# A change to a kernel

A Trainium2 kernel in Tile. Each change is traced through the code before it is run; then its result is given, and at the end why.

## The inputs

From the reference program:

~~~python
D_MODEL = 2048
BATCH = 1
SEQ = 512
DEPTH = 1
DEC_BATCH = 8
DEC_SEQ = 1
PAST_LEN = 2048
PAGE_SIZE = 128
HEAD_DIM = 128
N_MIX_HEADS = D_MODEL // HEAD_DIM
SB_HEADS = N_MIX_HEADS // 2
GDN_HEADS = N_MIX_HEADS - SB_HEADS
SB_WIDTH = SB_HEADS * HEAD_DIM
GDN_WIDTH = GDN_HEADS * HEAD_DIM
MIX_WIDTH = SB_WIDTH + GDN_WIDTH
SB_BLOCK = 128
SB_SCALE = HEAD_DIM ** -0.5
SB_LOGIT_BIAS_INIT = -8.0
GDN_CONV = 4
GDN_CONV_CH = 3 * GDN_WIDTH
GDN_CHUNK = 64
D_FF = ((8 * D_MODEL // 3 + 127) // 128) * 128
FFN_CONV = 3
PLE_DIM = 256
EPS = 1e-6
O_SB_Q = 0
O_SB_K = O_SB_Q + SB_WIDTH
O_SB_V = O_SB_K + SB_WIDTH
O_GDN_QKV = O_SB_V + SB_WIDTH
O_GDN_Z = O_GDN_QKV + GDN_CONV_CH
O_GDN_A = O_GDN_Z + GDN_WIDTH
O_GDN_B = O_GDN_A + GDN_HEADS
IN_COLS = O_GDN_B + GDN_HEADS
kernel_name = 'hymba_stickbreak_gdn_convffn_step'
_first_inputs = setup_inputs
_narrow_inputs = setup_inputs
~~~

The reference program's inputs, by name, type and shape:

~~~text
x_prompt: float32 [1, 512, 2048]
x_sample: float32 [8, 1, 2048]
cache_sb_k: float32 [1, 160, 128, 8, 128]
cache_sb_v: float32 [1, 160, 128, 8, 128]
page_table: int32 [8, 16]
state_gdn_conv: float32 [1, 8, 3, 3072]
state_gdn_rec: float32 [1, 8, 8, 128, 128]
state_ffn_conv: float32 [1, 8, 2, 5504]
p_prompt: float32 [1, 1, 512, 256]
p_sample: float32 [1, 8, 1, 256]
attn_norm: float32 [1, 2048]
w_in: float32 [1, 2048, 7184]
sb_logit_bias: float32 [1, 8]
sb_out_norm: float32 [1, 128]
gdn_conv_w: float32 [1, 4, 3072]
gdn_a_log: float32 [1, 8]
gdn_dt_bias: float32 [1, 8]
gdn_out_norm: float32 [1, 128]
w_out: float32 [1, 2048, 2048]
ffn_norm: float32 [1, 2048]
w_ffn_gate: float32 [1, 2048, 5504]
w_ffn_up: float32 [1, 2048, 5504]
ffn_conv_w: float32 [1, 3, 5504]
w_ffn_down: float32 [1, 5504, 2048]
ple_norm: float32 [1, 2048]
w_ple_gate: float32 [1, 2048, 2048]
w_ple_proj: float32 [1, 256, 2048]
final_norm: float32 [2048]
~~~

## The kernel

This version passes the check below. Parts that the changes do not touch are left out, as marked.

~~~python
import collections
import contextlib
import numpy as np
import concourse.bass as bass
import concourse.tile as tile
from concourse import mybir
F32 = mybir.dt.float32
F32R = mybir.dt.float32r
I32 = mybir.dt.int32
AF = mybir.ActivationFunctionType
ALU = mybir.AluOpType
AX = mybir.AxisListType
PSUM = bass.MemoryType.PSUM
DRAM = bass.MemoryType.DRAM
P = 128
D = 2048
T = 512
B = 8
TOK = T + B
HALF = TOK // 2
H = 8
HD = 128
KC = D // P
FF = 5504
FC = FF // P
FGROUPS = [9, 9, 9, 8, 8]
PAST = 2048
PAGE = 128
NPAGE = PAST // PAGE
DC = 4
NDC = HD // DC
SCALE = HD ** -0.5
EPS = 1e-6
NEG = -1e30
LATE = 30000
WB = (2, 2, 3)
VSPLIT = 4
AFTER = 2
MXB = 7
KK = 9.0
G_Q, G_KT, G_V, G_P, G_S, G_O = 9.0, 2.6, 19.5, 3.2, 3.2, 8.0
S_Z, S_Z2, S_L, S_PI, S_E, S_N = 1.9, 1.95, 11.0, 2.6, 4.5, 3.2
I_L = 3.2
SBC = 5
LSET = ()
IH = 1
EARLY = 3000
PPT = 12
SQ = [4]
PARTS = [[0, 1, 2, 3] + list(range(8, 16)), [4, 5, 6, 7]]
CST = ["ident", "upper", "tri", "carry", "mbias", "seld", "selg", "maskb", "ra", "rb"]
CSTW = [128, 128, 128, 128, 128, 32, 64, 8, 128, 128]
CSTO = {n: sum(CSTW[:i]) for i, n in enumerate(CST)}
VEC = ["attn", "ffn", "ple", "final", "sbn", "gdnn", "sbb", "sbbd", "alog", "dt", "alogp", "dtp", "gcw", "fcw"]
VECW = [16, 16, 16, 16, 1, 1, 8, 2, 8, 8, 1, 1, 96, 129]
VECO = {n: sum(VECW[:i]) for i, n in enumerate(VEC)}
def constants():
    i = np.arange(P)
    c = {}
    c["ident"] = np.eye(P)
    c["upper"] = i[:, None] <= i[None, :]
    c["slow"] = i[:, None] > i[None, :]
    c["tri"] = i[:, None] >= i[None, :]
    bh, r = i // 4, i % 4
    c["carry"] = (bh[:, None] == bh[None, :]) & (r[:, None] < r[None, :])
    c["mbias"] = np.where(i[:, None] < i[None, :], 0.0, NEG)
    s = np.zeros((P, 4, 8))
    s[i, (i // 4) % 4, i // 16] = 1
    c["seld"] = s.reshape(P, 32)
    c["selg"] = (i % 64)[:, None] == np.arange(64)[None, :]
    c["maskb"] = ((i % 64) // 8)[:, None] == np.arange(8)[None, :]
    ra = np.zeros((P, P))
    rb = np.zeros((P, P))
    for o in (0, 16):
        ra[o + i % 8, i] = 1
        rb[o + 8 + i % 8, i] = 1
    c["ra"], c["rb"] = ra, rb
    return np.ascontiguousarray(np.concatenate([np.asarray(c[n], np.float32) for n in CST + ["slow"]], axis=1))
def program(tc, i, o):
    nc = tc.nc
    V, S, G, PE = nc.vector, nc.scalar, nc.gpsimd, nc.tensor
    stack = {"left": [], "right": []}
    def pool(name, bufs, side="left", **kw):
        p = tc.tile_pool(name=name, bufs=bufs, side=side, reuse_waits="tile", **kw)
        e = p.__enter__()
        stack[side].append(p)
        return e
    def close(side="left", n=1):
        for _ in range(n):
            stack[side].pop().__exit__(None, None, None)
    dram = tc.tile_pool(name="scr", bufs=1, space=DRAM)
# ... lines 92 to 98 left out
    def mmt(name):
        return mp.tile([P, 2, 512], F32, name=name, tag="mm")
    def pst(name, tag="ps", bufs=1):
        return ps_pool.tile([P, 512], F32, name=name, tag=tag, bufs=bufs)
    flip = [0]
    def psr(name):
        flip[0] ^= 1
        return pst(name, f"rec{flip[0]}")
    cst = cp.tile([P, sum(CSTW)], F32, name="cst")
    vec = cp.tile([P, sum(VECW)], F32, name="vec")
    eps = cp.tile([P, 1], F32, name="eps")
    epsq = cp.tile([P, 1], F32, name="epsq")
    zero = cp.tile([P, 1], F32, name="zero")
    warm = cp.tile([P, 1], F32, name="warm")
    ones = cp.tile([P, P], F32, name="ones")
    slowr = cp.tile([P, P], F32R, name="slowr")
    def C(n):
        return ones if n == "ones" else cst[:, CSTO[n]:CSTO[n] + CSTW[CST.index(n)]]
    def VC(n, k=0, w=1):
        return vec[:, VECO[n] + k:VECO[n] + k + w]
    V.memset(eps, EPS)
    V.memset(epsq, 128.0 * EPS)
    V.memset(zero, 0.0)
    V.memset(ones, 1.0)
    def pv(t):
        return t[:, :, 0:256]
    def sv(t):
        return t[:, :, 256:260]
    def two(t):
        return t.rearrange("p (a c) -> p a c", a=2)
    def n4(t):
        return t.rearrange("p (n c) -> p n c", n=4)
    def q260(t):
        return t.rearrange("p (a c) -> p a c", a=2)
    class later:
        def __init__(self, by):
            self.by = by
        def __enter__(self):
            tc.cur_priority = tc.cur_priority + self.by
        def __exit__(self, *a):
            tc.cur_priority = tc.cur_priority - self.by
    def act_tiles(k):
        hi = ap_.tile([P, TOK], F32R, name=f"ah{k}")
        lo = ap_.tile([P, TOK], F32R, name=f"al{k}")
        return hi, lo
    def split_scaled(src, w, hi, lo):
        S.activation(hi, src, AF.Copy, scale=w)
        V.scalar_tensor_tensor(lo, src, w, hi.bitcast(F32), op0=ALU.mult, op1=ALU.subtract)
    def split(src, hi, lo):
        S.copy(hi, src)
        V.tensor_tensor(lo, src, hi.bitcast(F32), op=ALU.subtract)
    lanes = {}
    clock = [0.0]
    last_mm = [None]
    def spawn(lane, chain):
        lanes.setdefault(lane, [0.0, collections.deque()])[1].append(chain)
    def advance(lane):
        try:
            lane[0] = clock[0] + next(lane[1][0])
        except StopIteration:
            lane[1].popleft()
    def tick(us):
        clock[0] += us
        for lane in lanes.values():
            while lane[1] and lane[0] <= clock[0]:
                advance(lane)
    def drain(*names):
        for n in names:
            while n in lanes and lanes[n][1]:
                advance(lanes[n])
    def mmq(out, lhsT, rhs, start=True, stop=True):
        with tc.issue_after(last_mm[0]):
            return PE.matmul(out, lhsT=lhsT, rhs=rhs, start=start, stop=stop)
    def trq(out, x):
        with tc.issue_after(last_mm[0]):
            return PE.transpose(out, x, C("ident"))
    def load_logexp():
        return S.add_instruction(mybir.InstLoadActFuncSet(name=nc.get_next_instruction_name(), act_func_set_id=6,
                                                          engine=mybir.EngineType.Activation, ins=[], outs=[]))
    evacs = []
    last_wl = [None]
    def weights(src, n, cols=P, after=None, eng=None, pool=None):
        w = wp.tile([P, 8, P], F32, name="w", bufs=WB[0])[:, :n, :cols]
        wh = (pool or wp).tile([P, 8, P], F32R, name="wh", bufs=4 if pool else WB[1])[:, :n, :cols]
        wl = wp.tile([P, 8, P], F32R, name="wl", bufs=WB[2])[:, :n, :cols]
        nc.sync.dma_start(w, src)
        with contextlib.ExitStack() as st:
            if after is not None:
                st.enter_context(tc.issue_after(after))
            S.copy(wh, w)
        last_wl[0] = (eng or V).tensor_tensor(wl, w, wh.bitcast(F32), op=ALU.subtract).ins
        return wh, wl
    def products(srcs, units, acts, cols=P, eng=None, pool=None):
        pss = [mmt("mm") for _ in srcs]
        nk = len(acts)
        after = evacs[-2] if len(evacs) > 2 else None
        k = 0
        for u in units:
            ws = [weights(src[:, k:k + u], u, cols, after, eng, pool) for src in srcs]
            for kk in range(u):
                for ps, w in zip(pss, ws):
                    mm3(ps[:cols], w[0][:, kk, :], w[1][:, kk, :], acts[k], k == 0, k == nk - 1)
                k += 1
                tick(0.65 * len(pss))
        return pss
    def mm3(ps, wh, wl, act, first, last):
        hi, lo = act
        for n, (a, b) in enumerate(((wh, hi), (wh, lo), (wl, hi))):
            for hf in range(2):
                last_mm[0] = PE.matmul(ps[:, hf, 0:HALF], lhsT=a, rhs=b[:, hf * HALF:(hf + 1) * HALF],
                                       start=(first and n == 0), stop=(last and n == 2)).ins
    def product(src, units, acts, cols=P):
        return products([src], units, acts, cols)[0]
    def add_square(acc, src, first):
        if first:
            S.activation(acc, src, AF.Square)
        else:
            t = tp.tile([P, TOK], F32, name="sqt", bufs=SQ[0])
            S.activation(t, src, AF.Square)
            V.tensor_tensor(acc, acc, t, op=ALU.add)
    def rstd_of(parts, rp):
        v = tp.tile([P, TOK], F32, name="var", bufs=1)
        r = rp.tile([P, TOK], F32, name="rb", bufs=1)
        t = tp.tile([P, TOK], F32, name="sd", bufs=1)
# ... lines 223 to 234 left out
    acc = tp.tile([P, TOK], F32, name="acc", bufs=1)
    ppd = [dp.tile([P, TOK], F32, name=f"ppd{m}") for m in range(KC)]
    p_act = []
    def load_p(k):
        xr = tp.tile([P, TOK], F32, name="pr")
        nc.sync.dma_start(xr, i["p"][k])
        hi = tp.tile([P, TOK], F32R, name=f"ph{k}", bufs=1)
        lo = tp.tile([P, TOK], F32R, name=f"pl{k}", bufs=1)
        split(xr, hi, lo)
        p_act.append((hi, lo))
    xrs, sqs = [], [acc]
    def load_x(n):
        for k in range(len(xrs), len(xrs) + n):
            xr = tp.tile([P, TOK], F32, name=f"xr{k}", bufs=1)
# ... lines 249 to 253 left out
            else:
                t = tp.tile([P, TOK], F32, name=f"sq{k}", bufs=1)
# ... lines 256 to 258 left out
    def w_pp(j, lo=0, hi=8):
        return weights(i["w_pp"][j][:, lo:hi], hi - lo, eng=G if j else V)
    ppts = []
    def project(m, wh, wl, c):
# ... lines 263 to 265 left out
        t = tp.tile([P, TOK], F32, name="ppt", bufs=PPT)
        if m % 2 and m < 12:
            V.tensor_copy(q260(t), ps[:, :, 0:HALF])
        else:
# ... lines 270 to 291 left out
    slow = tp.tile([P, P], F32, name="slow", bufs=1)
# ... lines 293 to 310 left out
    def w_in(m):
        return product(i["w_in"][m], (8, 8), x_act)
# ... lines 313 to 315 left out
    dpool = pool("dec", 1, "right")
    gdnp = pool("gdn", 2, "right")
    tp = gdnp
    hpool = pool("query", 1)
    qs = [dpool.tile([P, 4, B], F32, name=f"qs{g}") for g in range(2)]
    ks = dpool.tile([P, H, B], F32, name="ks")
    vs = dpool.tile([P, H, B], F32, name="vs")
    mix_s = [cp.tile([P, w, B], F32, name=f"mix_s{w}_{j}") for j, w in enumerate((4, 4, 8))]
    mixd = [dp.tile([P, T], F32, name=f"mixd{k}") for k in range(2 * H)]
    pt = dpool.tile([P, 4], I32, name="pt")
    idx = dpool.tile([P, 2, NDC, 4], I32, name="idx")
# ... lines 327 to 331 left out
    def gather(src, g, dc):
        t = dpool.tile([P, 4, DC * PAGE], F32, name="kv", bufs=2)
        for pg in range(4):
            G.indirect_dma_start(out=t[:, pg], out_offset=None, in_=src,
                                 in_offset=bass.IndirectOffsetOnAxis(ap=idx[:, g, dc, pg:pg + 1], axis=0))
        return t.rearrange("p g (d t) -> p g d t", d=DC)
    def pstd(name):
        return pst(name, "dec")
    a2s = [None, None]
    def decode_k(g):
        if True:
            with later(-EARLY):
                qr = dpool.tile([P, P], F32, name="qr")
# ... lines 345 to 348 left out
                qd = dpool.tile([P, P], F32, name="qd")
                S.copy(qd, pq[:, :P])
            a2 = [dpool.tile([P, 4, PAGE], F32, name=f"dacc{j}") for j in range(2)]
# ... lines 352 to 368 left out
            inc = dpool.tile([P, 8 * PAGE], F32, name="inc", tag="junk")[:, :T]
# ... lines 370 to 372 left out
            nb = dpool.tile([P, 1], F32, name="nb")
# ... lines 374 to 378 left out
    def decode_v(g, lo=0, hi=NDC):
        if True:
            if lo == 0:
                ovs[g] = dpool.tile([P, P], F32, name="ov")
            A, ov = a2s[g], ovs[g]
            for dc in range(lo, hi):
                with later(LATE):
                    vt = gather(i["cv"], g, dc)
                    for d in range(DC):
                        junk = n4(dpool.tile([P, 8 * PAGE], F32, name="junk")[:, :4 * PAGE])
# ... lines 389 to 394 left out
            of = dpool.tile([P, 32], F32, name="os")
            S.copy(of, po[:, :32])
            sq = dpool.tile([P, 32], F32, name="sqs")
# ... lines 398 to 403 left out
    OFF = [0, 512, 896, 1152]
    def evac_nat(ps, nat, smp):
        e = S.copy(two(nat), pv(ps))
        evacs.append(e.ins)
        S.copy(smp.rearrange("p (a b) -> p a b", a=2), sv(ps))
        return e
    last_evac = [None]
    qd_ = [dp.tile([P, T], F32, name=f"qd{h}") for h in range(H)]
    def queries(h, ps, q):
        evac_nat(ps, q, qs[h // 4][:, h % 4])
        nc.sync.dma_start(qd_[h], q)
    for h in range(4):
        queries(h, first[h] if h < 2 else w_in(h), hpool.tile([P, T], F32, name="q", bufs=3))
    wab = hpool.tile([P, KC, 16], F32, name="wab")
    nc.sync.dma_start(wab, i["w_ab"])
    wabs = hpool.tile([P, KC, 32], F32R, name="wabs")
# ... lines 420 to 422 left out
    for k in range(KC):
        for j, w in ((0, 32), (1, 16)):
            for hf in range(2):
                PE.matmul(ps[:w, hf, 0:HALF], lhsT=wabs[:, k, 0:w], rhs=x_act[k][j][:, hf * HALF:(hf + 1) * HALF],
                          start=(k + j == 0), stop=(k == KC - 1 and j == 1))
    ab = hpool.tile([P, TOK], F32, name="ab")[:32]
    S.copy(q260(ab), ps[:32, :, 0:HALF])
    abs_ = dpool.tile([32, 8], F32, name="abs")
# ... lines 431 to 435 left out
    abt = dpool.tile([P, 4, 2, 16], F32, name="abt")
    S.copy(abt.rearrange("p n a h -> p (n a h)"), pab[:, :P])
    V.tensor_tensor(abt[:, :, 0], abt[:, :, 0], abt[:, :, 1], op=ALU.add)
    def gates(a_in, b_in, alog, dt, shape, nm):
        g = dpool.tile([P] + shape, F32, name=f"{nm}g")
        be = dpool.tile([P] + shape, F32, name=f"{nm}b")
        t = dpool.tile([P] + shape, F32, name=f"{nm}t")
        ea = dpool.tile([P] + shape, F32, name=f"{nm}e")
# ... lines 444 to 460 left out
    eg = dpool.tile([P, 3, 4, 8], F32, name="eg")
    S.activation(eg.rearrange("p a n h -> p (a n h)"), pg[:, :96], AF.Exp)
    neg = dpool.tile([P, 4, 8], F32, name="neg")
    V.tensor_scalar(neg, eg[:, 0], -1.0, None, op0=ALU.mult)
    decode_k(0)
    close()
    sbp = pool("sb", 1, "right")
    hpool = pool("gdnk", 1)
    ipool = pool("inv", 1)
    ed = [dp.tile([P, T], F32, name=f"ed{h}") for h in range(H)]
    Es = []
    gs = [hpool.tile([P, 4, H], F32R, name=f"gs{j}") for j in range(2)]
    split(gt, *gs)
    def decays(h):
        mgs = []
        for j in range(2):
            mg = hpool.tile([P, T], F32R, name=f"mg{j}")
            if j:
                for n in range(4):
                    S.activation(n4(mg)[:, n], C("upper"), AF.Copy, scale=gs[1].bitcast(F32)[:, n, h:h + 1])
            else:
                V.tensor_tensor(n4(mg), C("upper").unsqueeze(1).broadcast_to([P, 4, P]),
                                gs[0].bitcast(F32)[:, :, h].unsqueeze(2).broadcast_to([P, 4, P]), op=ALU.mult)
            mgs.append(mg)
        yield 3.0
        pd = psr("pd")
        for j in range(2):
            mmq(pd, slowr, mgs[j], j == 0, j == 1)
        E = hpool.tile([P, T], F32, name="E", bufs=3)
        S.activation(E, pd, AF.Exp)
        V.tensor_tensor(n4(E), n4(E), C("upper").unsqueeze(1).broadcast_to([P, 4, P]), op=ALU.mult)
        nc.sync.dma_start(ed[h], E)
        Es.append(E)
    for h in range(2):
        spawn("d", decays(h))
    drain("d")
    ghist = dpool.tile([P, 24, B, 3], F32, name="ghist")
    nc.sync.dma_start(ghist, i["gconv"])
    gcp = dpool.tile([P, 24, 3], F32, name="gcp")
    cs = dpool.tile([P, 3, B, H], F32, name="cs")
    def conv(ps, rs, cw, hist, width, nm):
        hw = width - 1
        cb = tp.tile([P, hw + T + B * width], F32, name=f"cb{nm}")
        samp = cb[:, hw + T:].rearrange("p (b f) -> p b f", f=width)
        G.memset(cb[:, 0:hw], 0.0)
        cur = samp[:, :, hw].rearrange("p (a b) -> p a b", a=2)
        if rs is None:
            evacs.append(S.copy(two(cb[:, hw:hw + T]), pv(ps)).ins)
            S.copy(cur, sv(ps))
        else:
            V.tensor_tensor(two(cb[:, hw:hw + T]), pv(ps), pv(q260(rs)), op=ALU.mult)
            V.tensor_tensor(cur, sv(ps), sv(q260(rs)), op=ALU.mult)
        S.copy(samp[:, :, 0:hw], hist)
        L = T + B * width
        y = tp.tile([P, L], F32, name=f"y{nm}")
        S.activation(y, cb[:, 0:L], AF.Copy, scale=cw[:, 0:1])
        for j in range(1, width):
            V.scalar_tensor_tensor(y, cb[:, j:j + L], cw[:, j:j + 1], y, op0=ALU.mult, op1=ALU.add)
        return cb, samp, y, y[:, T:].rearrange("p (b f) -> p b f", f=width)[:, :, width - 1]
    def gdn_conv(part, h, nm, cpool):
        m = part * H + h
        ps = w_in(24 + m)
        cb, samp, y, ys = conv(ps, None, VC("gcw", 4 * m, 4), ghist[:, m], 4, "g")
        S.copy(gcp[:, m], cb[:, T:T + 3])
        S.copy(ghist[:, m], samp[:, :, 1:4])
        c = cpool.tile([P, T], F32, name=nm, bufs=1 if nm == "gv" else 2)
        S.activation(c, y[:, 0:T], AF.Silu)
        S.activation(cs[:, part, :, h], ys, AF.Silu)
        return c
    def square_sums(c):
        sq = dpool.tile([P, T], F32, name="sqn", tag="sqh")
        S.activation(sq, c, AF.Square)
        pn = pst("pn")
        for n in range(4):
            mmq(pn[:, n:n + 1], sq[:, P * n:P * n + P], C("ones")[:, 0:1])
        return pn[:, 0:4]
    zs = dpool.tile([P, H, B], F32, name="zs")
    kd = [dp.tile([P, T], F32, name=f"kd{h}") for h in range(H)]
    ld = [dp.tile([P, 8, P], F32, name=f"ld{h}") for h in range(H // 2)]
    blk = ipool.tile([P, 32, 32], F32, name="blk", tag="i0")
    ssk = dpool.tile([P, 4, H], F32, name="ssk")
    bk = dpool.tile([P, 4, H], F32, name="bk")
    def k_chain(h, k, t0):
        nc.sync.dma_start(kd[h], k)
        yield max(0.0, t0 + KK - clock[0])
        pk = pst("pk")
        for n in range(4):
            kn = k[:, P * n:P * n + P]
            mmq(pk[:, P * n:P * n + P], kn, kn)
        jk = hpool.tile([P, 4, P], F32, name="jk")
        for n in range(4):
            V.scalar_tensor_tensor(jk[:, n], n4(pk)[:, n], 1.0, C("ident"), op0=ALU.mult, op1=ALU.mult, accum_out=ssk[:, n, h:h + 1])
        V.scalar_tensor_tensor(bk[:, :, h], ssk[:, :, h], EPS, bt[:, :, h], op0=ALU.add, op1=ALU.mult)
        V.reciprocal(bk[:, :, h], bk[:, :, h])
        L = hpool.tile([P, T], F32, name="L", bufs=2)
        for n in range(4):
            V.scalar_tensor_tensor(n4(L)[:, n], n4(pk)[:, n], bk[:, n, h:h + 1], n4(Es[h])[:, n], op0=ALU.mult, op1=ALU.mult)
        lh = ld[h // 2][:, 4 * (h % 2):4 * (h % 2) + 4]
        nc.sync.dma_start(lh, n4(L))
        for j in range(4):
            nc.sync.dma_start(blk[32 * j + 4 * h:32 * j + 4 * h + 4],
                              lh[32 * j:32 * j + 32, :, 32 * j:32 * j + 32].rearrange("s n c -> n s c"))
    for h in range(H):
        if h + 2 < H:
            spawn("d", decays(h + 2))
        spawn("k", k_chain(h, gdn_conv(1, h, "gk", hpool), clock[0]))
    drain("d", "k")
    X = ipool.tile([P, 32, 32], F32, name="X", tag="i1")
    XT = ipool.tile([P, 32, 32], F32, name="XT", tag="i2")
    tb = ipool.tile([P, 256], F32, name="tb", tag="i3")
    G.memset(X, 0.0)
    for r in range(32):
        G.memset(X[:, r, r:r + 1], 1.0)
    for j in range(31):
        nr, ncol = 31 - j, j + 1
# ... lines 576 to 583 left out
    xd = dp.tile([P, 32, 32], F32, name="xd")
    xtd = dp.tile([P, 32, 32], F32, name="xtd")
# ... lines 586 to 590 left out
    for n in range(2):
        M = ipool.tile([P, 2, 8, 64], F32, name=f"mlow{n}")
        zt1 = ipool.tile([P, 8, 128], F32, name=f"zt1{n}")
        TT = ipool.tile([P, 8, P], F32, name=f"TT{n}")
        for t in (M, zt1, TT):
            G.memset(t, 0.0)
        isets.append((M, zt1[:, :, 0:64], zt1[:, :, 64:128], TT))
    def four(nm, f, alloc=None):
        ps = (alloc or pst)(nm)
        for n in range(4):
            f(n4(ps)[:, n], n)
        return ps
    td = [dp.tile([P, 8, P], F32, name=f"td{h}") for h in range(H // 2)]
    def invert(hp):
        M, ZF, T1, TT = isets[hp % 2]
        M32, M64, Z2 = M[:, 0], M[0:64, 1], M[64:128, 1]
        for j in range(4):
            a, b = 32 * j, 32 * j + 32
            src = slice(32 * j + 8 * hp, 32 * j + 8 * hp + 8)
            c = a % 64
            nc.sync.dma_start(T1[a:b, :, c:c + 32], xd[src].rearrange("n r c -> r n c"))
            nc.sync.dma_start(TT[a:b, :, a:b], xtd[src].rearrange("n r c -> r n c"))
        lh = ld[hp]
        for a in (0, 64):
            nc.sync.dma_start(M32[a:a + 32, :, a // 2:a // 2 + 32], lh[a:a + 32, :, a + 32:a + 64])
        nc.sync.dma_start(M64, lh[0:64, :, 64:128])
        def level(nm, lhsT, rhs, w, rows=P):
            ps = pst(nm, "rec1")
            for n in range(8):
                mmq(ps[:rows, w * n:w * n + w], lhsT(n), rhs(n))
            return ps[:, :8 * w].rearrange("p (n c) -> p n c", n=8)
        yield I_L
        pz = level("pz1", lambda n: M32[:, n], lambda n: T1[:, n, 0:32], 32, 64)
        for a in (0, 32):
            V.tensor_copy(ZF[2 * a + 32:2 * a + 64, :, a:a + 32], pz[a:a + 32])
        yield I_L
        pp = level("pp", lambda n: TT[:, n, 0:64], lambda n: ZF[:, n, 0:32], 32, 64)
        V.tensor_scalar(T1[32:64, :, 0:32], pp[32:64], -1.0, None, op0=ALU.mult)
        yield I_L
        pt_ = level("ppt", lambda n: ZF[:, n], lambda n: TT[:, n].rearrange("p (a b c) -> p a b c", a=2, b=2)[:, :, 1], 64, 64)
        for a in (0, 32):
            V.tensor_scalar(TT[2 * a:2 * a + 32, :, 2 * a + 32:2 * a + 64], pt_[a:a + 32, :, a:a + 32], -1.0, None, op0=ALU.mult)
        yield I_L
        pz = level("pz2", lambda n: M64[:, n], lambda n: T1[0:64, n], 64, 64)
        S.copy(Z2, pz[0:64])
        yield I_L
        pq = level("pq2", lambda n: Z2[:, n], lambda n: TT[64:128, n, 64:128], 64, 64)
        V.tensor_scalar(TT[0:64, :, 64:128], pq[0:64], -1.0, None, op0=ALU.mult)
        nc.sync.dma_start(td[hp], TT)
    def gate_z(h):
        pz = w_in(48 + h)
        zt = qpool.tile([P, T], F32, name="zt", bufs=2)
        evacs.append(S.activation(two(zt), pv(pz), AF.Silu).ins)
        S.activation(zs[:, h].rearrange("p (a b) -> p a b", a=2), sv(pz), AF.Silu)
        return zt
    def psb(name):
        flip[0] ^= 1
        return pst(name, ("ps", "rec0")[flip[0]])
    def head_norm(po, w, dst):
        osb = sbp.tile([P, 640], F32, name="osb")[:, :T]
        S.copy(osb, po)
        sq = dpool.tile([P, T], F32, name="sqh")
        S.activation(sq, po, AF.Square)
        yield S_N
        pn = psb("pn")
        mmq(pn, C("ones"), sq)
        S.activation(sq, pn, AF.Ln, bias=eps, scale=1.0 / HD)
        S.activation(sq, sq, AF.Exp, scale=-0.5)
        V.scalar_tensor_tensor(osb, osb, w, sq, op0=ALU.mult, op1=ALU.mult)
        nc.sync.dma_start(dst, osb)
    def sb_head(h):
        qT = sbp.tile([P, T], F32, name="q", bufs=2)
        nc.sync.dma_start(qT, qd_[h])
        ps = w_in(H + h)
        kT = sbp.tile([P, T], F32, name="kT", bufs=2)
        evac_nat(ps, kT, ks[:, h])
        nc.sync.dma_start(o["kp"][h], kT)
        vT = sbp.tile([P, T], F32, name="vT")
        spawn("sb", sb_chain(h, qT, kT, vT, clock[0]))
        ps = w_in(2 * H + h)
        last_evac[0] = evac_nat(ps, vT, vs[:, h])
        nc.sync.dma_start(o["vp"][h], vT)
    def sb_chain(h, qT, kT, vT, t0):
        if h == 4:
            drain("gdn0")
        mb = sbp.tile([P, P], F32, name="mb")
        S.activation(mb, C("mbias"), AF.Identity, bias=VC("sbb", h))
        z = sbp.tile([P, 1280], F32, name="z")
        for j in range(4):
            w = T - P * j
            if j % 2 == 0:
                yield S_Z2 if j else max(0.0, t0 + S_Z - clock[0])
            pz = psb("pz")
            mmq(pz[:, :w], kT[:, P * j:P * j + P], qT[:, P * j:])
            V.scalar_tensor_tensor(z[:, OFF[j]:OFF[j] + P], pz[:, :P], SCALE, mb, op0=ALU.mult, op1=ALU.add)
            if j < 3:
                S.activation(z[:, OFF[j] + P:OFF[j] + w], pz[:, P:w], AF.Identity, bias=VC("sbb", h), scale=SCALE)
        l = sbp.tile([P, 1280], F32, name="l")
        ab = S.activation(l, z, AF.Abs)
        if h in LSET:
            with tc.issue_after(ab.ins):
                ab = load_logexp()
        with tc.issue_after(ab.ins):
            S.activation(l, l, AF.Exp, scale=-1.0)
        S.activation(l, l, AF.Ln, bias=1.0)
        V.scalar_tensor_tensor(l, z, 0.0, l, op0=ALU.max, op1=ALU.add)
        sm = sbp.tile([P, 640], F32, name="sm", tag="osb")
        s1, s0 = sm[:, 0:256], sm[:, 256:640]
        S.copy(s1[:, 0:P], l[:, OFF[2]:OFF[2] + P])
        S.copy(s0[:, 0:P], l[:, OFF[1]:OFF[1] + P])
        V.tensor_tensor(s1[:, P:], l[:, OFF[2] + P:OFF[2] + 256], l[:, OFF[3]:], op=ALU.add)
        V.tensor_tensor(s0[:, P:], l[:, OFF[1] + P:OFF[1] + 384], s1, op=ALU.add)
        rest = [s0, s1, l[:, OFF[3]:]]
        yield max(S_L, t0 + 10.4 + S_Z - clock[0])
        pvt = psb("pvt")
        for j in range(4):
            trq(pvt[:, P * j:P * j + P], vT[:, P * j:P * j + P])
        v = sbp.tile([P, T], F32, name="vtok")
        S.copy(v, pvt)
        for j in (3, 2, 1, 0):
            w = T - P * j
            lj = l[:, OFF[j]:OFF[j] + w]
            if j % 2:
                yield S_PI
            pi = psb("pi")
            mmq(pi[:, :w], C("tri"), lj, True, j == 3)
            if j < 3:
                mmq(pi[:, P:w], C("ones"), rest[j], False, True)
            zj = z[:, OFF[j]:OFF[j] + w]
            V.tensor_tensor(zj, zj, pi[:, :w], op=ALU.subtract)
        S.activation(z, z, AF.Exp)
        yield S_E
        po = psb("po")
        for j in range(4):
            w = T - P * j
            mmq(po[:, P * j:], v[:, P * j:P * j + P], z[:, OFF[j]:OFF[j] + w], j == 0, j == 3)
        yield from head_norm(po, VC("sbn"), mixd[h])
    for h in range(4):
        queries(4 + h, w_in(4 + h), sbp.tile([P, T], F32, name="q", bufs=2))
        sb_head(h)
        if h == 0:
            with tc.issue_after(last_evac[0].ins):
                S.activation(ssk, ssk, AF.Ln, bias=eps)
                S.activation(ssk, ssk, AF.Exp, scale=0.5)
        if h == IH:
            for hp in range(4):
                spawn(f"inv{hp % 2}", invert(hp))
    decode_k(1)
    decode_v(1, 0, VSPLIT)
    drain("inv0", "inv1")
    close()
    qpool = pool("gdnq", 1)
    hpool = pool("gdnh", 1)
    def rsqrt4(pl, x):
        seed = pl.tile([P, 4], I32, name="seed")
        y = pl.tile([P, 4], F32, name="rs")
        t = pl.tile([P, 4], F32, name="rt")
        V.tensor_scalar(seed, x.bitcast(I32), 1, None, op0=ALU.logical_shift_right)
        V.tensor_scalar(seed, seed, -1, 0x5F3759DF, op0=ALU.mult, op1=ALU.add)
        g = seed.bitcast(F32)
        for n in range(3):
            V.tensor_tensor(t, g, g, op=ALU.mult)
            V.scalar_tensor_tensor(t, t, -0.5, x, op0=ALU.mult, op1=ALU.mult)
            V.scalar_tensor_tensor(y, t, 1.5, g, op0=ALU.add, op1=ALU.mult)
            g = y
        return y
    def gdn_head(h):
        q = gdn_conv(0, h, "gq", qpool)
        t0 = clock[0]
        vz = []
        spawn(f"gdn{h % 2}", gdn_chain(h, q, vz, t0))
        vz.append(gdn_conv(2, h, "gv", qpool))
        vz.append(gate_z(h))
    def gdn_chain(h, q, vz, t0):
        k = qpool.tile([P, T], F32, name="krl", bufs=2)
        E = qpool.tile([P, T], F32, name="erl", bufs=2)
        nc.sync.dma_start(k, kd[h])
        nc.sync.dma_start(E, ed[h])
        TT = qpool.tile([P, 4, P], F32, name="trl", bufs=2)
        nc.sync.dma_start(TT, td[h // 2][:, 4 * (h % 2):4 * (h % 2) + 4])
        yield max(4.0, t0 + G_Q - clock[0])
        eq = hpool.tile([P, 4], F32, name="eq", bufs=2)
        V.tensor_scalar(eq, square_sums(q), HD * EPS, HD * EPS * EPS, op0=ALU.mult, op1=ALU.add)
        def sl(t, n):
            return t[:, P * n:P * n + P]
        yield G_KT
        pqk = four("pqk", lambda d, n: mmq(d, sl(k, n), sl(q, n)))
        AT = E
        V.tensor_tensor(AT, pqk, E, op=ALU.mult)
        yield G_KT
        pkt = four("pkt", lambda d, n: trq(d, sl(k, n)))
        kt = hpool.tile([P, 4, P], F32, name="kt", bufs=2)
        V.tensor_tensor(kt, n4(pkt), eg[:, 1, :, h].unsqueeze(2).broadcast_to([P, 4, P]), op=ALU.mult)
        yield max(G_KT, t0 + G_V - clock[0])
        v = vz[0]
        pvt = four("pvt", lambda d, n: trq(d, sl(v, n)))
        vt = hpool.tile([P, 4, P], F32, name="vt", bufs=2)
        V.tensor_tensor(vt, n4(pvt), ssk[:, :, h].unsqueeze(2).broadcast_to([P, 4, P]), op=ALU.mult)
        O = vt
        par = h % 2
        if par == 0:
            drain("sb")
        St = None
        for n in range(4):
            pr = pst("pr", f"rec{par}")
            if n:
                yield G_S
                mmq(pr[:, 0:P], sl(k, n), St)
                mmq(pr[:, P:2 * P], sl(q, n), St)
                R = hpool.tile([P, P], F32, name=f"R{par}")
                V.scalar_tensor_tensor(R, pr[:, 0:P], neg[:, n, h:h + 1], vt[:, n], op0=ALU.mult, op1=ALU.add)
                qS = hpool.tile([P, P], F32, name=f"qS{par}")
                S.activation(qS, pr[:, P:2 * P], AF.Copy, scale=eg[:, 0, n, h:h + 1])
            else:
                R = vt[:, 0]
            yield G_P
            mmq(pr[:, 0:P], TT[:, n], R)
            vn = hpool.tile([P, P], F32, name=f"vn{par}")
            S.activation(vn, pr[:, 0:P], AF.Copy, scale=bk[:, n, h:h + 1])
            yield G_P
            mmq(pr[:, 2 * P:3 * P], kt[:, n], vn)
            mmq(pr[:, 3 * P:4 * P], sl(AT, n), vn)
            S2 = hpool.tile([P, P], F32, name=f"St{par}", bufs=2)
            if n:
                V.scalar_tensor_tensor(S2, St, eg[:, 2, n, h:h + 1], pr[:, 2 * P:3 * P], op0=ALU.mult, op1=ALU.add)
                V.tensor_tensor(O[:, n], pr[:, 3 * P:4 * P], qS, op=ALU.add)
            else:
                V.tensor_copy(S2, pr[:, 2 * P:3 * P])
                V.tensor_copy(O[:, n], pr[:, 3 * P:4 * P])
            St = S2
        nc.sync.dma_start(o["recp"][h], St)
        ss = hpool.tile([P, 4], F32, name="ss")
        jk = hpool.tile([P, P], F32, name=f"R{par}")
        for n in range(4):
            S.activation(jk, O[:, n], AF.Square, accum_out=ss[:, n:n + 1])
        V.scalar_tensor_tensor(ss, ss, 1.0 / HD, eq, op0=ALU.mult, op1=ALU.add)
        rs = rsqrt4(hpool, ss)
        V.tensor_tensor(O, O, rs.unsqueeze(2).broadcast_to([P, 4, P]), op=ALU.mult)
        yield G_O
        zt = vz[1]
        pot = four("pot", lambda d, n: trq(d, O[:, n]), lambda nm: pst(nm, f"rec{par}"))
        mo = zt
        V.scalar_tensor_tensor(mo, pot, VC("gdnn"), zt, op0=ALU.mult, op1=ALU.mult)
        nc.sync.dma_start(mixd[H + h], mo)
    for h in range(H):
        gdn_head(h)
    nc.sync.dma_start(o["gcp"], gcp)
    nc.sync.dma_start(o["gcs"], ghist)
    def delta_decode():
        cf = cs.rearrange("p a b h -> p a (b h)")
        sq = dpool.tile([P, 2, 64], F32, name="sqd")
        S.activation(sq, cf[:, 0:2], AF.Square)
        pn = pstd("pn")
        PE.matmul(pn[:, :128], lhsT=C("ones"), rhs=sq.rearrange("p a c -> p (a c)"), start=True, stop=True)
        S.activation(sq[:, 0], pn[:, 0:64], AF.Ln, bias=epsq, scale=128.0)
        S.activation(sq[:, 1], pn[:, 64:128], AF.Ln, bias=eps, scale=1.0)
        S.activation(sq, sq, AF.Exp, scale=-0.5)
        V.tensor_tensor(cf[:, 0:2], cf[:, 0:2], sq, op=ALU.mult)
        rep = dpool.tile([P, 8 * PAGE], F32, name="rep", tag="junk")[:, :3 * P].rearrange("p (a r c) -> p a r c", a=3, r=2)
        V.tensor_copy(rep, cf.unsqueeze(2).broadcast_to([P, 3, 2, 64]))
        pr = pstd("pr")
        for a in range(3):
            PE.transpose(pr[:, P * a:P * a + P], rep[:, a].rearrange("p r c -> p (r c)"), C("ident"))
        qkv = dpool.tile([P, 3, P], F32, name="qkv")
        S.copy(qkv.rearrange("p a d -> p (a d)"), pr[:, :3 * P])
        qp, kp, vpf = qkv[:, 0], qkv[:, 1], qkv[:, 2]
        vp = dpool.tile([P, 64], F32, name="vp")
        for hf in range(2):
            V.tensor_copy(vp[64 * hf:64 * hf + 64], vpf[64 * hf:64 * hf + 64, 64 * hf:64 * hf + 64])
        pab2 = pstd("pab2")
        abp = dpool.tile([P, 2], F32, name="abp")
        j8 = dpool.tile([P, 8], F32, name="j8")
        for a, nm in enumerate(("ra", "rb")):
            PE.matmul(pab2[:, 8 * a:8 * a + 8], lhsT=C(nm)[:32], rhs=abs_, start=True, stop=True)
        for a in range(2):
            V.scalar_tensor_tensor(j8, pab2[:, 8 * a:8 * a + 8], 1.0, C("maskb"), op0=ALU.mult, op1=ALU.mult,
                                   accum_out=abp[:, a:a + 1])
        gd, bd = gates(abp[:, 0:1], abp[:, 1:2], VC("alogp"), VC("dtp"), [1], "d")
        V.reciprocal(bd, bd)
        egd = dpool.tile([P, 1], F32, name="egd")
        S.activation(egd, gd, AF.Exp)
        def state(c):
            t = dpool.tile([P, 2, 1024], F32, name="st", tag="kv", bufs=2)
            nc.sync.dma_start(t.rearrange("p a c -> p (a c)"), i["rec"][:, c * 2048:c * 2048 + 2048])
            return t
        sqk = dpool.tile([P, 2, 64], F32, name="sqk")
        with later(LATE):
            for c in range(4):
                t = state(c)
                for a in range(2):
                    ch = c * 2 + a
                    s3 = t[:, a].rearrange("p (k v) -> p k v", v=64)
                    for w, vecp in enumerate((qp, kp)):
                        tmp = dpool.tile([P, 8 * PAGE], F32, name="gtmp", tag="junk").rearrange("p (k v) -> p k v", k=16)
                        V.tensor_tensor(tmp, s3, vecp[:, 16 * ch:16 * ch + 16].unsqueeze(2).broadcast_to([P, 16, 64]), op=ALU.mult)
                        part = sqk[:, w] if ch == 0 else dpool.tile([P, 64], F32, name="dpart")
# ... lines 887 to 890 left out
        vnw = dpool.tile([P, 64], F32, name="vnw")
        V.tensor_tensor(vnw, vp, sqk[:, 1], op=ALU.subtract)
        V.tensor_scalar(vnw, vnw, bd, None, op0=ALU.mult)
        qk = dpool.tile([P, 1], F32, name="qk")
        jq = dpool.tile([P, P], F32, name="jq", tag="qr")
        V.scalar_tensor_tensor(jq, qp, 1.0, kp, op0=ALU.mult, op1=ALU.mult, accum_out=qk)
        of = dpool.tile([P, P], F32, name="of", tag="qd")
# ... lines 898 to 903 left out
        og = dpool.tile([P, 64], F32, name="og")
        S.copy(og, po[:, :64])
        sq2 = dpool.tile([P, 64], F32, name="sq2")
# ... lines 907 to 914 left out
    def delta_update(kp, vnw, egd, state):
        for c in range(4):
            t = state(c)
            for a in range(2):
                ch = c * 2 + a
                s3 = t[:, a].rearrange("p (k v) -> p k v", v=64)
                tmp = dpool.tile([P, 8 * PAGE], F32, name="gtmp", tag="junk").rearrange("p (k v) -> p k v", k=16)
                V.tensor_tensor(tmp, kp[:, 16 * ch:16 * ch + 16].unsqueeze(2).broadcast_to([P, 16, 64]),
                                vnw.unsqueeze(1).broadcast_to([P, 16, 64]), op=ALU.mult)
                V.scalar_tensor_tensor(s3, s3, egd, tmp, op0=ALU.mult, op1=ALU.add)
            nc.sync.dma_start(o["recs"][:, c * 2048:c * 2048 + 2048], t.rearrange("p a c -> p (a c)"))
    dd = delta_decode()
    decode_v(1, VSPLIT)
    for h in range(4, H):
        sb_head(h)
        if h == SBC:
            drain("gdn0", "gdn1")
            close(n=2)
            fpool = pool("res", 1)
            mpool = pool("mix", 1)
            NRES = 9
            hres = [fpool.tile([P, TOK], F32, name=f"h{m}") for m in range(NRES)]
    nc.sync.dma_start(o["ks"], ks)
    nc.sync.dma_start(o["vs"], vs)
    for part in range(2):
        mix_act = []
        if part:
            drain("sb")
        for k in PARTS[part]:
            if part:
                xr = tp.tile([P, 547], F32, name="mx", tag="cbg")[:, :TOK]
            else:
                xr = mpool.tile([P, TOK], F32, name="mx", bufs=MXB)
# ... lines 948 to 952 left out
        if part == 0:
            close()
            fpool2 = pool("res2", 1)
            hres += [fpool2.tile([P, TOK], F32, name=f"h{m}") for m in range(NRES, KC)]
        for m in range(KC):
# ... lines 958 to 960 left out
            else:
                xr = tp.tile([P, 544], F32, name="xr", tag="yg")[:, :TOK]
# ... lines 963 to 965 left out
    def norm_act(wname):
        acts = []
        acc = npool.tile([P, TOK], F32, name="acc")
        for k in range(KC):
            hi, lo = act_tiles(k)
            split_scaled(hres[k], VC(wname, k), hi, lo)
            acts.append((hi, lo))
        for k in range(KC):
            add_square(acc, hres[k], k == 0)
        return acts, acc
# ... lines 976 to 981 left out
    fhist = gpool.tile([P, FC, B, 2], F32, name="fhist")
    nc.sync.dma_start(fhist, i["fconv"])
    fcp = gpool.tile([P, FC, 2], F32, name="fcp")
    fcs = gpool.tile([P, FC, B, 2], F32, name="fcs")
    f0 = 0
    for gsz in FGROUPS:
        g_act = []
        for c in range(gsz):
# ... lines 990 to 996 left out
            sl_ = tp.tile([P, TOK], F32, name="sl")
# ... lines 998 to 1002 left out
            hi = gpool.tile([P, TOK], F32R, name=f"gh{c}")
            lo = gpool.tile([P, TOK], F32R, name=f"gl{c}")
# ... lines 1005 to 1018 left out
    accf = gpool.tile([P, TOK], F32, name="accf")
    def ple_gate(m, ps, c, t, pp):
        h = hres[m][:, c]
        wide = len(ps.shape) > 2
        V.tensor_tensor(q260(t) if wide else t, ps, q260(rstd[0]) if wide else rstd[0][:, c], op=ALU.mult)
        sg = S.activation(t, t, AF.Sigmoid)
        V.tensor_tensor(t, t, pp[:, c], op=ALU.mult)
        V.tensor_tensor(h, h, t, op=ALU.add)
        return sg
    def ple_in(m):
        pp = tp.tile([P, TOK], F32, name="pp", bufs=3)
        nc.sync.dma_start(pp, ppd[m])
        return pp
    full = slice(0, TOK)
    for m in range(KC - 2):
# ... lines 1034 to 1036 left out
        ple_gate(m, ps[:, :, 0:HALF], full, tp.tile([P, TOK], F32, name="pg"), ple_in(m))
# ... lines 1038 to 1041 left out
    for m in tail:
        for u in range(2):
            w = wp.tile([P, 8, P], F32, name="w", bufs=WB[0])
            wh = gpool.tile([P, 8, P], F32R, name=f"th{m}_{u}")
            wl = gpool.tile([P, 8, P], F32R, name=f"tl{m}_{u}")
# ... lines 1047 to 1051 left out
    def final_norm(hf, sqs):
# ... lines 1053 to 1057 left out
        v = gpool.tile([P, HALF], F32, name="fv")
        r = gpool.tile([P, HALF], F32, name=f"fr{hf}")
        t = gpool.tile([P, HALF], F32, name="ft")
# ... lines 1061 to 1065 left out
        for m in range(0, KC, 2):
            y = gpool.tile([P, 2, HALF], F32, name="y", bufs=7)
# ... lines 1068 to 1072 left out
    for hf in range(2):
        c = slice(hf * HALF, (hf + 1) * HALF)
        for j, m in enumerate(tail):
            ps = mmt("mm")[:, 0, 0:HALF]
            for k in range(KC):
                if hf and j == 0 and k == 8:
                    final_norm(0, sqs[0])
                wh, wl = wt[m, k // 8]
                hi, lo = g_act[k]
                for n, (a, b) in enumerate(((wh, hi), (wh, lo), (wl, hi))):
                    with tc.issue_after(last_mm[0]):
                        last_mm[0] = PE.matmul(ps, lhsT=a[:, k % 8], rhs=b[:, c], start=(k == 0 and n == 0),
                                               stop=(k == KC - 1 and n == 2)).ins
            sg = ple_gate(m, ps, c, tp.tile([P, TOK], F32, name="pg")[:, 0:HALF], pps[j])
            sq = tp.tile([P, TOK], F32, name="sqt")[:, 0:HALF]
# ... lines 1088 to 1097 left out
def layout(a):
    f = np.ascontiguousarray
    d = {}
    def halves(p, s):
        return f(np.concatenate([p[0][:256], s[:4, 0], p[0][256:], s[4:, 0]], axis=0).T.reshape(-1, P, TOK))
    def wl(w):
        k, m = w.shape
        return f(w.reshape(k // P, P, m // P, P).transpose(2, 1, 0, 3))
# ... lines 1106 to 1135 left out
    v["gdnn"] = a["gdn_out_norm"][0][:, None]
    sb, al, dt = a["sb_logit_bias"][0], a["gdn_a_log"][0], a["gdn_dt_bias"][0]
    v["sbb"] = np.broadcast_to(sb, (P, 8))
    h4 = (i // 4) % 4
    v["sbbd"] = np.stack([sb[h4], sb[4 + h4]], axis=1)
    v["alog"] = np.broadcast_to(al, (P, 8))
    v["dt"] = np.broadcast_to(dt, (P, 8))
# ... lines 1143 to 1148 left out
OUTS = {"y": [KC, P, TOK], "kp": [H, P, T], "vp": [H, P, T], "ks": [P, H, B], "vs": [P, H, B], "gcp": [P, 24, 3],
# ... lines 1150 to 1164 left out
def kernel(**inputs):
# ... lines 1166 to 1170 left out
    for n, a in lay.items():
        arrays[f"in_{n}"] = a
        ins[n] = nc.dram_tensor(f"in_{n}", a.shape, mybir.dt.from_np(a.dtype), kind="ExternalInput").ap()
    for n, s in OUTS.items():
        outs[n] = nc.dram_tensor(f"out_{n}", s, F32, kind="ExternalOutput").ap()
# ... lines 1176 to 1180 left out
~~~

## The check

Each version is built for the chip and then run in the instruction-level simulator with its race detector on. The run must end, and the outputs must be finite and agree with the reference within bounds. A version can fail by a data race, a semaphore race, a deadlock, NaN or inf, wrong values, a read of memory that it has not written, or a refusal by the build. The simulator fills memory that was never written with NaN and refuses most reads of bytes that still belong to an earlier tile. Tile gives a tile its slot at its first write; tiles of one tag take their slots in the order in which the code first writes them, while other ready work may be reordered; a deadlock over slots is found when the kernel is built.

## Change 1, to the kernel above

~~~diff
--- before.py
+++ after.py
@@ -39,7 +39,7 @@
 MXB = 7
 KK = 9.0
 G_Q, G_KT, G_V, G_P, G_S, G_O = 9.0, 2.6, 19.5, 3.2, 3.2, 8.0
-S_Z, S_Z2, S_L, S_PI, S_E, S_N = 1.9, 1.95, 11.0, 2.6, 4.5, 3.2
+S_Z, S_Z2, S_L, S_PI, S_E, S_N = 2.6, 2.6, 11.0, 2.6, 4.5, 3.2
 I_L = 3.2
 SBC = 5
 LSET = ()
@@ -166,6 +166,10 @@
         for n in names:
             while n in lanes and lanes[n][1]:
                 advance(lanes[n])
+    done = set()
+    def until(lane, mark):
+        while mark[1] >= 0 and mark not in done and lane in lanes and lanes[lane][1]:
+            advance(lanes[lane])
     def mmq(out, lhsT, rhs, start=True, stop=True):
         with tc.issue_after(last_mm[0]):
             return PE.matmul(out, lhsT=lhsT, rhs=rhs, start=start, stop=stop)
@@ -523,6 +527,10 @@
         cb, samp, y, ys = conv(ps, None, VC("gcw", 4 * m, 4), ghist[:, m], 4, "g")
         S.copy(gcp[:, m], cb[:, T:T + 3])
         S.copy(ghist[:, m], samp[:, :, 1:4])
+        if nm == "gv":
+            until(f"gdn{(h - 1) % 2}", ("gv", h - 1))
+        if nm == "gq":
+            until(f"gdn{h % 2}", ("end", h - 2))
         c = cpool.tile([P, T], F32, name=nm, bufs=1 if nm == "gv" else 2)
         S.activation(c, y[:, 0:T], AF.Silu)
         S.activation(cs[:, part, :, h], ys, AF.Silu)
@@ -639,6 +647,7 @@
         nc.sync.dma_start(td[hp], TT)
     def gate_z(h):
         pz = w_in(48 + h)
+        until(f"gdn{h % 2}", ("end", h - 2))
         zt = qpool.tile([P, T], F32, name="zt", bufs=2)
         evacs.append(S.activation(two(zt), pv(pz), AF.Silu).ins)
         S.activation(zs[:, h].rearrange("p (a b) -> p a b", a=2), sv(pz), AF.Silu)
@@ -659,12 +668,14 @@
         V.scalar_tensor_tensor(osb, osb, w, sq, op0=ALU.mult, op1=ALU.mult)
         nc.sync.dma_start(dst, osb)
     def sb_head(h):
+        until("sb", ("z", h - 1))
         qT = sbp.tile([P, T], F32, name="q", bufs=2)
         nc.sync.dma_start(qT, qd_[h])
         ps = w_in(H + h)
         kT = sbp.tile([P, T], F32, name="kT", bufs=2)
         evac_nat(ps, kT, ks[:, h])
         nc.sync.dma_start(o["kp"][h], kT)
+        until("sb", ("v", h - 1))
         vT = sbp.tile([P, T], F32, name="vT")
         spawn("sb", sb_chain(h, qT, kT, vT, clock[0]))
         ps = w_in(2 * H + h)
@@ -685,6 +696,7 @@
             V.scalar_tensor_tensor(z[:, OFF[j]:OFF[j] + P], pz[:, :P], SCALE, mb, op0=ALU.mult, op1=ALU.add)
             if j < 3:
                 S.activation(z[:, OFF[j] + P:OFF[j] + w], pz[:, P:w], AF.Identity, bias=VC("sbb", h), scale=SCALE)
+        done.add(("z", h))
         l = sbp.tile([P, 1280], F32, name="l")
         ab = S.activation(l, z, AF.Abs)
         if h in LSET:
@@ -707,6 +719,7 @@
             trq(pvt[:, P * j:P * j + P], vT[:, P * j:P * j + P])
         v = sbp.tile([P, T], F32, name="vtok")
         S.copy(v, pvt)
+        done.add(("v", h))
         for j in (3, 2, 1, 0):
             w = T - P * j
             lj = l[:, OFF[j]:OFF[j] + w]
@@ -784,6 +797,7 @@
         yield max(G_KT, t0 + G_V - clock[0])
         v = vz[0]
         pvt = four("pvt", lambda d, n: trq(d, sl(v, n)))
+        done.add(("gv", h))
         vt = hpool.tile([P, 4, P], F32, name="vt", bufs=2)
         V.tensor_tensor(vt, n4(pvt), ssk[:, :, h].unsqueeze(2).broadcast_to([P, 4, P]), op=ALU.mult)
         O = vt
@@ -832,6 +846,7 @@
         mo = zt
         V.scalar_tensor_tensor(mo, pot, VC("gdnn"), zt, op0=ALU.mult, op1=ALU.mult)
         nc.sync.dma_start(mixd[H + h], mo)
+        done.add(("end", h))
     for h in range(H):
         gdn_head(h)
     nc.sync.dma_start(o["gcp"], gcp)
~~~

### Trace

1. The diff, hunk by hunk.
 - `S_Z, S_Z2` go from 1.9, 1.95 to 2.6, 2.6: when `sb_chain` issues its `pz` steps (PSUM tags `ps`/`rec0`).
 - `done` and `until` are added: host-side code that advances a lane's generator until a mark is set.
 - `gdn_conv`: `until` before the first write of `gv` (1 slot) and `gq` (2 slots).
 - `gate_z`: `until` before `zt` (2 slots).
 - `sb_head`: `until` before `qT` (tag `q`, 2 slots) and before `vT` (1 slot).
 - `done.add` in `sb_chain` (`z`, `v`) and `gdn_chain` (`gv`, `end`). No shapes, addresses or operands change.

2. Does `until` end, and can it enter a running generator? It stops on `mark in done` or on an empty lane; for h=0 `mark[1] >= 0` is false, and ("end", -1) for h=1 is skipped too. Every call is in main code, outside the generators. The nested calls are `drain("gdn0")` in `sb_chain` at h==4 and `drain("sb")` in even `gdn_chain`s. A re-entry needs gdn chain 6 to reach its `drain("sb")` inside sb chain 4. Chain 6 gets there about 19.5 us after its t0, while heads 6 and 7 still supply 20.8 + 31.2 us of ticks before `sb_head(4)`. No re-entry.

3. Can `until` push a chain past data not yet written? `until("sb", ("v", h-1))` stops at the previous head, whose `vT` was evacuated by the end of `sb_head(h-1)`. `until(..., ("gv", h-1))` needs `vz[0]` and `("end", h-2)` needs `vz[1]`; both were appended before `gdn_head(h)`. An advance runs on to the next yield, into `pr` of tag `rec{par}`, after `drain("sb")` when par is 0. Every source has a traced writer.

4. Slots behind the new calls. `qT(h)` follows ("z", h-1), so the reads of the older `qT` are in the program before the new write; `vT(h)` follows the transposes of `vT(h-1)`; `gq`, `gv` and `zt` likewise follow their last readers. These calls order slot reuse soundly.

5. What does the timing constant move? A tile held over a yield matters: `head_norm` writes `sq` (dpool, `sqh`, one slot), does `yield S_N`, then issues `mmq(pn, C("ones"), sq)`. `square_sums` in a gdn chain writes `sqn` with `tag="sqh"`, then its own `pn` in PSUM tag `ps`. Does head 3's norm still finish before gdn chain 0 calls `square_sums`?

6. Clock by hand. A `w_in` is 16 ticks of 0.65, that is 10.4. Lines creating `first` are left out; two sources through `products` would give 16 × 1.3 = 20.8. Then `w_in(2)`, `w_in(3)`: 41.6. Eight `gk`: 124.8. sb heads 0 to 2 at 31.2 each: 218.4. `queries(7)` and `w_in(H+3)`: 239.2 = t0 of sb chain 3. Its v projection ends at 249.6; `decode_k` and `decode_v` print no tick; gq of head 0 ends at 260.0 = t0 of gdn chain 0.

7. gdn chain 0 starts at 260.65 and yields max(4, 8.35), so it wakes at 269.0, on tick 269.1. That is 29.9 after sb t0. It calls `square_sums` there.

8. sb chain 3 with the new values, relative to t0 and rounded to ticks: z 2.6, j=2 at 5.2, +11 gives 16.25, then two `S_PI` = 2.6, then 4.5 as 4.55 and 3.2 as 3.25. With 2.6 counted as exactly four ticks, the second half of `head_norm` is at 29.25, before 29.9. The margin is one tick, and `sb` precedes `gdn0` in `lanes` on a tie. The old values give 27.95, and 29.25 even with two late ticks.

9. Is 2.6 four ticks in floating point? Between 128 and 256 the clock's spacing is 2^-45; 0.65 ends in fraction .8 of a unit and rounds up, so four additions are not below 2.6: z and j=2 are on time. The PI steps start at 239.2 + 16.25 = 255.45 and cross 256. There the spacing is 2^-44; 0.65 has fraction .4 and rounds down, so four additions fall short of the rounded 2.6 by one to two units. `lane[0] <= clock[0]` fails, and each PI takes five ticks, 3.25.

10. This corrects step 8: 16.25 + 3.25 + 3.25 = 22.75, first half of `head_norm` at 27.3, second half at 30.55. `square_sums` at 29.9 now falls between them. No `until` covers it: at h=0 in gdn their marks are negative, and the `("v", h-1)` call does not finish sb chain 3. `drain("sb")` comes only after G_V.

11. What does that interleave build? `sqn` needs the one `sqh` slot, whose release needs head 3's remaining reads of `sq`, the first being its `mmq(pn, ...)`. Which bank tag has that `pn`? `psr` flips 8 times in the printed decays; `psb` flips 11 times a head (4 pz, pvt, 4 pi, po, pn), so after four heads 44. The total is even, `flip[0]` is 0, and the tag is `ps`, `bufs=1`.

12. Tag `ps` is first written in code order: `square_sums`' `pn`, then head 3's `pn`. So head 3's `pn` waits for `square_sums`' `pn`, which waits for `sqn`, which waits for `sq`'s slot, which waits for head 3's `pn`. Reordering other ready work cannot break this: both tag orders are fixed. The `issue_after` in `mmq` points only at the last projection matmul and plays no part.

13. Weighing. The new marks are sound, and no race or unwritten read appears. The fault is the later sb timing, which splits `head_norm` around `square_sums` and closes a ring over `sqh` and `ps`, found when the kernel is built. It rests on the clock of 239.2 (the lines for `first` are unseen) and on the even flip count. The forecast is a deadlock over slots.

Verdict before the run: it deadlocks (chance of passing: 23 in 100).

### Result

The version deadlocked.

~~~text
DeadlockException: Deadlock detected!
Tile krl_7480 (needed by I-7482, InstDMACopy from kernel.py::780) is waiting for a slot of tag 'krl' (without tag= or offset=, a tile's tag is its name) of pool 'gdnq' (bufs=2); all of that tag's slots are held by krl_6554, krl_6989.
Tile erl_7481 (needed by I-7483, InstDMACopy from kernel.py::781) is waiting for a slot of tag 'erl' (without tag= or offset=, a tile's tag is its name) of pool 'gdnq' (bufs=2); all of that tag's slots are held by erl_6555, erl_6990.
Tile trl_7484 (needed by I-7485, InstDMACopy from kernel.py::783) is waiting for a slot of tag 'trl' (without tag= or offset=, a tile's tag is its name) of pool 'gdnq' (bufs=2); all of that tag's slots are held by trl_6558, trl_6993.
Tile q_11591 (needed by I-11592, InstDMACopy from kernel.py::673) is waiting for a slot of tag 'q' (without tag= or offset=, a tile's tag is its name) of pool 'sb' (bufs=2); all of that tag's slots are held by q_10903, q_11227.
Tile mb_11536 (needed by I-11537, InstActivation from kernel.py::688) is waiting for a slot of tag 'mb' (without tag= or offset=, a tile's tag is its name) of pool 'sb' (bufs=1); all of that tag's slots are held by mb_11085.
Tile sqn_6663 (needed by I-6664, InstActivation from kernel.py::540) is waiting for a slot of tag 'sqh' of pool 'dec' (bufs=1); all of that tag's slots are held by sqh_6636.
Tile gv_7127 (needed by I-7128, InstActivation from kernel.py::535) is waiting for a slot of tag 'gv' (without tag= or offset=, a tile's tag is its name) of pool 'gdnq' (bufs=1); all of that tag's slots are held by gv_6701.
Tile cbg_8073 (needed by I-8074, InstMemset from kernel.py::509) is waiting for a slot of tag 'cbg' (without tag= or offset=, a tile's tag is its name) of pool 'gdn' (bufs=2); all of that tag's slots are held by cbg_7594, cbg_7912.
[cut]
~~~

## Trying a fix

Steps 11 and 12 found this ring: in the message `sqn_6663` waits for tag `sqh` of pool `dec`, whose one slot `sqh_6636` holds. The repair must keep `sq` off the `yield S_N`; squaring `osb` afterwards frees `po` early and needs no further slot.

~~~diff
--- before.py
+++ after.py
@@ -659,7 +659,7 @@
         osb = sbp.tile([P, 640], F32, name="osb")[:, :T]
         S.copy(osb, po)
+        yield S_N
         sq = dpool.tile([P, T], F32, name="sqh")
-        S.activation(sq, po, AF.Square)
-        yield S_N
+        S.activation(sq, osb, AF.Square)
         pn = psb("pn")
         mmq(pn, C("ones"), sq)
~~~

The write of `sq` and its last read now lie in one step, so no `square_sums` can come between them in code order, whatever the clock. Only `osb` stays over the yield, in a tag that the `sb` lane alone uses, and `po` needs only its copy. Values are the same F32 data, and no space is added. The remaining risk is a second ring among the new timings, or in left-out lines, that this one hid. Chance of passing: 84 in 100.

The patched version passed the check.

The run confirms that the patch cures the fault for the check, with every line of the change kept; it was not run on a chip. The `Square` gives up its place before `yield S_N`. The try's "must keep `sq` off the `yield S_N`" is too strong: a tag of its own for `sqn` would also break the ring, given the space. The run prints neither clock nor tags, and no risk that the forecast named showed up.

## Why change 1 failed

A tile that one lane holds over a yield, in a tag with no free slot, must not be waited for by another lane if the holder's remaining reads wait in turn for that lane's later writes, here through the code order of a second one-slot tag. Two tags then fix opposite orders, and the scheduler may not swap either. The rule follows from first writes of one tag being kept in code order.

Before the change, timing alone kept the norm ahead: by the clock of step 6 its second half came at 29.25 at the latest, against a wake at 29.9.

On a chip. The build stops while the instructions are being ordered, so no program exists and nothing reaches a chip.

The trace in hindsight. Steps 10 to 12 decided it. Step 2 holds: after chain 6's t0, head 6 supplies 20.8 and head 7 31.2.

Step 8's 29.25 for the new values counts 2.6 as four ticks, and step 10 replaces it: 27.3 + 3.25 gives 30.55. Step 8's 27.95 for the old values is false by step 9's own rounding: their PI steps start at 239.2 + 14.95 = 254.15, so the second lies wholly above 256 and takes five ticks, which gives 28.6, or 29.25 if the first is late too. Step 8's bound of 29.25 with two late ticks holds.

The clock of 239.2 rests on the left-out lines for `first`, and the rounding argument rests on that clock. The even flip count, and with it the tag `ps`, rests on no left-out line calling `psr` or `psb`. The message supports the order that results but prints no clock, and its printed part shows no `ps` line. That the patched version passes bears out that holding `sq` over the yield was a needed link of the ring; it does not test the rounding by itself.

To carry over. When a delay constant in an interleaved trace changes, recompute which chain wakes between the write and the last read of any tile whose one-slot tag another chain shares, and, where that chain's first write of the tag falls in the gap, check that nothing the holder still has to do waits for that write.
